# A change to a kernel

A Trainium2 kernel in Tile. Each change is traced through the code before it is run; then its result is given, and at the end why.

## The inputs

From the reference program:

~~~python
D_MODEL = 2048
BATCH = 1
SEQ = 256
DEPTH = 1
MIX_WIDTH = D_MODEL
MLA_V = 128
MLA_HEADS = (MIX_WIDTH // 2) // MLA_V
MLA_NOPE = 128
MLA_ROPE = 64
MLA_QK = MLA_NOPE + MLA_ROPE
Q_LORA = D_MODEL // 4
KV_LORA = D_MODEL // 4
DIFF_V = 128
DIFF_HEADS = (MIX_WIDTH - MLA_HEADS * MLA_V) // DIFF_V
DIFF_QK = 64
DIFF_ROT = DIFF_QK // 4
ROPE_THETA = 500000.0
D_FF = -(-8 * D_MODEL // (3 * 256)) * 256
Q_BLOCK = 128
EPS = 1e-6
IN_SPLITS = (Q_LORA, KV_LORA, MLA_ROPE,
             DIFF_HEADS * 2 * DIFF_QK, DIFF_HEADS * 2 * DIFF_QK, DIFF_HEADS * DIFF_V)
IN_COLS = sum(IN_SPLITS)
kernel_name = "hybrid_mla_diffattn_parallel_heads"
_drawn_inputs = setup_inputs
def setup_inputs(seed: int = 0) -> dict:
    key = jax.random.key(seed)
    ks = jax.random.split(key, 24)
    f = jnp.float32
    def nrm(k, shape, fan_in):
        return jax.random.normal(k, shape, f) * (fan_in ** -0.5)
    def gain(k, n):
        return 1.0 + 0.02 * jax.random.normal(k, (DEPTH, n), f)
    return {
        "x": jax.random.normal(ks[0], (BATCH, SEQ, D_MODEL), f),
        "attn_norm": gain(ks[1], D_MODEL),
        "w_in": nrm(ks[2], (DEPTH, D_MODEL, IN_COLS), D_MODEL),
        "q_latent_norm": gain(ks[3], Q_LORA),
        "w_q_up": nrm(ks[4], (DEPTH, Q_LORA, MLA_HEADS * MLA_QK), Q_LORA),
        "kv_latent_norm": gain(ks[5], KV_LORA),
        "w_kv_up": nrm(ks[6], (DEPTH, KV_LORA, MLA_HEADS * (MLA_NOPE + MLA_V)), KV_LORA),
        "mla_q_norm": gain(ks[7], MLA_QK),
        "mla_k_norm": gain(ks[8], MLA_QK),
        "mla_out_norm": gain(ks[9], MLA_V),
        "diff_q_norm": gain(ks[10], DIFF_QK),
        "diff_k_norm": gain(ks[11], DIFF_QK),
        "lambda_q1": 0.1 * jax.random.normal(ks[12], (DEPTH, DIFF_QK), f),
        "lambda_k1": 0.1 * jax.random.normal(ks[13], (DEPTH, DIFF_QK), f),
        "lambda_q2": 0.1 * jax.random.normal(ks[14], (DEPTH, DIFF_QK), f),
        "lambda_k2": 0.1 * jax.random.normal(ks[15], (DEPTH, DIFF_QK), f),
        "diff_out_norm": gain(ks[16], DIFF_V),
        "w_o": nrm(ks[17], (DEPTH, MIX_WIDTH, D_MODEL), MIX_WIDTH),
        "ffn_norm": gain(ks[18], D_MODEL),
        "w_gate": nrm(ks[19], (DEPTH, D_MODEL, D_FF), D_MODEL),
        "w_up": nrm(ks[20], (DEPTH, D_MODEL, D_FF), D_MODEL),
        "w_down": nrm(ks[21], (DEPTH, D_FF, D_MODEL), D_FF),
    }
def setup_inputs(seed=0):
    import zlib
    import numpy as np
    out = dict(_drawn_inputs(seed))
    spreads = {}
    factors = {'q_latent_norm': 5.683,
     'kv_latent_norm': 3.675,
     'mla_q_norm': 5.163,
     'mla_k_norm': 5.074,
     'mla_out_norm': 4.485,
     'diff_q_norm': 5.651,
     'diff_k_norm': 6.211,
     'lambda_q2': 8.0,
     'diff_out_norm': 6.033,
     'ffn_norm': 4.86}
    for name, (base, spread) in spreads.items():
        noise = np.random.default_rng([zlib.crc32(name.encode()), seed]).standard_normal(out[name].shape)
        drawn = base * np.exp(spread * noise) if base else spread * noise
        out[name] = __import__('jax').numpy.asarray(drawn.astype(out[name].dtype))
    for name, factor in factors.items():
        out[name] = (out[name] * factor).astype(out[name].dtype)
    return out
~~~

## The kernel

This version passes the check below. Parts that the changes do not touch are left out, as marked.

~~~python
import math
from contextlib import ExitStack
import numpy as np
import concourse.bass as bass
import concourse.tile as tile
from concourse import mybir
F32 = mybir.dt.float32
F32R = mybir.dt.float32r
BF16 = mybir.dt.bfloat16
AF = mybir.ActivationFunctionType
ALU = mybir.AluOpType
AX = mybir.AxisListType
P = 128
S = 256
NT = S // P
D = 2048
DFF = 5632
H = 8
NOPE, ROPE, QK = 128, 64, 192
LORA = 512
DQK, DROT = 64, 16
THETA = 500000.0
EPS = 1e-6
LAMBDA_INIT = 0.8 - 0.6 * math.exp(-0.3 * 0)
NEG = -1e38
FFN_COLS = [1024, 1024, 1024, 1024, 1024, 512]
FFN_PARTS = [[0, 1], [2, 3], [4, 5]]
GROUPS = {"ckv": (D, 576), "cq": (D, 512), "dq": (D, 1024), "dk": (D, 1024), "dv": (D, 1024)}
GROUPS |= {"kup": (LORA, 1024), "vup": (LORA, 1024), "qn": (LORA, 1024), "qr": (LORA, 512)}
GROUPS |= {"o0": (D, 1024), "o1": (D, 1024)}
for _g, _c in enumerate(FFN_COLS):
    GROUPS[f"gate{_g}"] = (D, _c)
    GROUPS[f"up{_g}"] = (D, _c)
for _p, _gs in enumerate(FFN_PARTS):
    for _n in range(2):
        GROUPS[f"down{_p}{_n}"] = (sum(FFN_COLS[g] for g in _gs), 1024)
def blocks_of(cols):
    n = -(-cols // 512)
    return [(i * (cols // n), cols // n) for i in range(n)]
GC = {}
# ... lines 41 to 48 left out
NG = _at
CC = {}
# ... lines 51 to 54 left out
NCST = _at
def body(ctx, tc, a):
    nc = tc.nc
    act, dve, pool, pe = nc.scalar, nc.vector, nc.gpsimd, nc.tensor
    const = ctx.enter_context(tc.tile_pool(name="const", bufs=1))
    wsp = ctx.enter_context(tc.tile_pool(name="wsp", bufs=4))
    outer = ctx.enter_context(tc.tile_pool(name="outer", bufs=1))
    wraw = ctx.enter_context(tc.tile_pool(name="wraw", bufs=3))
    small = ctx.enter_context(tc.tile_pool(name="small", bufs=4))
    psA = ExitStack()
    ps = psA.enter_context(tc.tile_pool(name="ps", bufs=1, space=bass.MemoryType.PSUM))
    G = const.tile([P, NG], F32, name="G")
    cst = const.tile([P, NCST], F32, name="cst")
    def g(name, i=None):
        lo, hi = GC[name]
        return G[:, lo:hi] if i is None else G[:, lo + i : lo + i + 1]
    def c(name):
        lo, hi = CC[name]
        return cst[:, lo:hi]
    ident = c("id")
    rot = [0]
    banks = {"at": 1, "acc": 0, "free": 0}
    def bank(kind):
        own = banks["at"] if kind == "acc" else 1 - banks["at"]
        i = 4 * own + banks[kind] % 4
        banks[kind] += 1
        return banks["ps"].tile([P, 512], F32, name="acc" if kind == "acc" else "tr", tag=f"p{i}")
    def change_over():
        banks["at"] ^= 1
        banks["acc"] = banks["free"] = 0
    def acc_tile(wide):
        if "ps" in banks:
            return bank("acc")
        tag, n = "acc", 4
        if wide:
            if rot[0] % 6 >= 4:
                tag, n = "sc", 2
            rot[0] += 1
        return ps.tile([P, 512], F32, name="acc", tag=tag, bufs=n)
    def tr_tile():
        if "ps" in banks:
            return bank("free")
        return ps.tile([P, 512], F32, name="tr", tag="tr", bufs=2)
    def sc_tile():
        return ps.tile([P, 512], F32, name="sc", tag="sc", bufs=2)
    def stream(name, lhs, evac, bg=(), wide=False, pre=None, by=None, defer=False, last=False):
        k, cols = GROUPS[name]
        blocks = blocks_of(cols)
        src = a["w_" + name].rearrange("(t p) f -> t p f", p=P)
        nkc = k // P
        acc = [[acc_tile(wide) for _ in blocks] for _ in range(NT)]
        bg = list(bg)
        slots = NT * (by or nkc)
        done = [0]
        def chunk(parts, tts, blks):
            for tt in tts:
                for kc, hi, lo in parts:
                    xh, xl = lhs(kc, tt)
                    for b0, bn in blks:
                        o = acc[tt][b0 // bn][:, :bn]
                        pe.matmul(o, lhsT=xh, rhs=hi[:, b0 : b0 + bn], start=kc == 0, stop=False)
                        pe.matmul(o, lhsT=xh, rhs=lo[:, b0 : b0 + bn], start=False, stop=False)
                    for b0, bn in blks:
                        o = acc[tt][b0 // bn][:, :bn]
                        pe.matmul(o, lhsT=xl, rhs=hi[:, b0 : b0 + bn], start=False, stop=kc == nkc - 1)
                    upto = len(bg) * min(NT * kc + tt + 1, slots) // slots
                    while done[0] < upto:
                        bg[done[0]]()
                        done[0] += 1
        for t in range(nkc // 2):
            raw = wraw.tile([P, 2, 1024], F32, name="raw")
            wt = src[t].rearrange("p (j f) -> p j f", j=2)
            if pre:
                pre(t, lambda j: nc.sync.dma_start(out=raw[:, j : j + 1, :cols], in_=wt[:, j : j + 1]))
            if not pre or t:
                nc.sync.dma_start(out=raw[:, :, :cols], in_=wt)
            parts = []
            for j in range(2):
                hi = wsp.tile([P, 1024], F32R, name="whi")
                lo = wsp.tile([P, 1024], F32R, name="wlo")
                act.copy(out=hi[:, :cols], in_=raw[:, j, :cols])
                dve.tensor_tensor(
                    out=lo[:, :cols], in0=raw[:, j, :cols], in1=hi[:, :cols].bitcast(F32), op=ALU.subtract
                )
                parts.append((2 * t + j, hi, lo))
                if not (last and t == nkc // 2 - 1):
                    chunk(parts, range(NT), blocks)
                    parts = []
            for tt in range(NT if parts else 0):
                for b in range(len(blocks)):
                    chunk(parts, [tt], [blocks[b]])
                    evac(tt, b, *blocks[b], acc[tt][b][:, : blocks[b][1]])
        if last:
            return None
        if "ps" in banks:
            change_over()
        def finish():
            for tt in range(NT):
                for b, (b0, bn) in enumerate(blocks):
                    evac(tt, b, b0, bn, acc[tt][b][:, :bn])
        if defer:
            return finish
        finish()
    def stream7(name, lhs, order, sums, evac, bg=(), by=2, early=None):
        src = a["w_" + name].rearrange("(t p) f -> t p f", p=P)
        F = ffn["F"]
        bg = list(bg)
        done = [0, 0]
        final = [t for t in order if t in sums][-1]
        lasts = {i: order[-1] if i in (2, 3, 4, 8) else final for i in range(1, 9)}
        assert order[0] not in sums and order[-1] not in sums
        p = {}
        def background():
            done[1] += 1
            while done[0] < min(len(bg), len(bg) * done[1] // (4 * by)):
                bg[done[0]]()
                done[0] += 1
        def product(i, t, parts):
            first = i not in p
            if first:
                p[i] = bank("acc" if i in (2, 3, 4, 8) else "free")
            n = 3 * len(parts)
            k = 0
            for xh, xl, wh, wl in parts:
                for x, w in ((xh, wh), (xh, wl), (xl, wh)):
                    k += 1
                    pe.matmul(p[i], lhsT=x, rhs=w, start=first and k == 1, stop=t == lasts[i] and k == n)
        def cut(hi, lo, in_):
            act.copy(out=hi, in_=in_)
            dve.tensor_tensor(out=lo, in0=in_, in1=hi.bitcast(F32), op=ALU.subtract)
        def pieces():
            return [wsp.tile([P, 1024], F32R, name=n) for n in ("whi", "wlo")]
        def seven(t, raw):
            th = [F.tile([P, 1024], F32R, name=f"th{i}") for i in range(2)]
            tl = [F.tile([P, 1024], F32R, name=f"tl{i}") for i in range(2)]
            b1, b2 = pieces(), pieces()
            T = F.tile([P, 1024], F32, name="T")
# ... lines 192 to 203 left out
            S = [(sums[t][0][:, i], sums[t][1][:, i]) for i in range(4)]
            k1, k2 = 2 * t, 2 * t + 1
            def of(ops, half):
                return tuple(x[:, 512 * half : 512 * half + 512] for x in ops)
            for i, x, w in (
                (1, lhs(k1, 0), of(b1, 0)),
                (2, lhs(k2, 0), of(b2, 0)),
                (3, S[3], of(b2, 1)),
                (5, S[0], of((th[0], tl[0]), 0)),
                (7, S[2], of((th[0], tl[0]), 1)),
                (6, S[1], of((th[1], tl[1]), 0)),
                (4, lhs(k2, 1), of((th[1], tl[1]), 1)),
            ):
                product(i, t, [(*x, *w)])
                if i in (2, 5, 7, 4):
                    background()
        def eight(t, raw):
            w = []
            for j in range(2):
                w.append(pieces())
                cut(*w[j], raw[:, j])
            def part(i, j):
                tt, half = {2: (0, 0), 3: (0, 1), 4: (1, 0), 8: (1, 1)}[i]
                return (*lhs(2 * t + j, tt), *(v[:, 512 * half : 512 * half + 512] for v in w[j]))
            if t != order[-1]:
                for j in range(2):
                    for i in (2, 3, 4, 8):
                        product(i, t, [part(i, j)])
                        if i in (3, 8):
                            background()
            else:
                for i in (2, 3, 4, 8):
                    product(i, t, [part(i, j) for j in range(2)])
                    background()
        u = {}
        for t in order:
            raw = wraw.tile([P, 2, 1024], F32, name="raw")
            nc.sync.dma_start(out=raw, in_=src[t].rearrange("p (j f) -> p j f", j=2))
            if t in sums:
                seven(t, raw)
            else:
                eight(t, raw)
            if t == final:
                u = {i: F.tile([P, 512], F32, name="ev", bufs=6) for i in (2, 3, 4, 8)}
                act.copy(out=u[2], in_=p[1])
                for o, b, x in ((3, 6, 2), (4, 7, 3), (8, 5, 4), (3, 5, 3)):
                    dve.tensor_tensor(out=u[o], in0=p[b], in1=u[x], op=ALU.add)
                for i, tt, b in ((2, 0, 0), (4, 1, 0), (8, 1, 1), (3, 0, 1)) if early else ():
                    early(tt, b, u[i])
        assert done[0] == len(bg)
        change_over()
        for i, tt, b in ((2, 0, 0), (3, 0, 1), (4, 1, 0), (8, 1, 1)):
            evac(tt, b, p[i], u[i])
    def sums7(name, hi, lo):
        F = ffn["F"]
        parts = [F.tile([P, 4, P], F32R, name=name + x) for x in "hl"]
        def f():
            h = F.tile([P, 2, S], F32, name="h", tag="ev", bufs=6)
            c = F.tile([P, 4, P], F32, name="hc", tag="ev", bufs=6)
            dve.tensor_tensor(out=h, in0=hi.bitcast(F32), in1=lo.bitcast(F32), op=ALU.add)
            a11, a12, a21, a22 = h[:, 0, :P], h[:, 1, :P], h[:, 0, P:], h[:, 1, P:]
            for o, in0, in1, op in (
                (0, a21, a22, ALU.add), (2, a11, a21, ALU.subtract),
                (1, c[:, 0], a11, ALU.subtract), (3, a12, c[:, 1], ALU.subtract),
            ):
                dve.tensor_tensor(out=c[:, o], in0=in0, in1=in1, op=op)
            act.copy(out=parts[0], in_=c)
            dve.tensor_tensor(out=parts[1], in0=c, in1=parts[0].bitcast(F32), op=ALU.subtract)
        return parts, f
    def rstd_of(ss, n, r):
        shape = list(r.shape)
        dve.tensor_scalar(out=ss, in0=ss, scalar1=1.0 / n, scalar2=EPS, op0=ALU.mult, op1=ALU.add)
        e = neghalf
        for d in shape[1:-1]:
            e = e.unsqueeze(1)
        pool.tensor_tensor(out=r, in0=ss, in1=e.to_broadcast(shape), op=ALU.pow)
        return r
    def rstd_tile(name, shape):
        return small.tile(shape, F32, name=name, tag=name, bufs=1)
    def nop():
        pass
    def both(f, h):
        def run():
            f()
            h()
        return run
    flip = [0]
    def copy(out, in_, scale=None):
        flip[0] ^= 1
        if flip[0]:
            act.activation(out=out, in_=in_, func=AF.Copy, scale=1.0 if scale is None else scale)
        elif scale is None:
            dve.tensor_copy(out=out, in_=in_)
        else:
            dve.tensor_scalar(out=out, in0=in_, scalar1=scale, scalar2=None, op0=ALU.mult)
    def split(hi, lo, in_, gain):
        act.activation(out=hi, in_=in_, func=AF.Copy, scale=gain)
        dve.scalar_tensor_tensor(
            out=lo, in0=in_, scalar=gain, in1=hi.bitcast(F32), op0=ALU.mult, op1=ALU.subtract
        )
    neghalf = const.tile([P, 1], F32, name="neghalf")
    pool.memset(neghalf, -0.5)
    warm = const.tile([P, 1], F32, name="warm")
    act.activation(out=warm, in_=neghalf, func=AF.Exp)
    zeros = wsp.tile([P, 512], BF16, name="zeros", tag="wlo")
    dve.memset(zeros, 0.0)
    idle = tr_tile()
    for _ in range(10):
        pe.matmul(idle, lhsT=zeros[:, :P], rhs=zeros, start=True, stop=True)
    A = ExitStack()
    att = A.enter_context(tc.tile_pool(name="att", bufs=1))
    def nat8(name):
        return att.tile([P, NT, 1024], F32, name=name, tag="nat8", bufs=3)
    def nat4(name):
        return att.tile([P, NT, 512], F32, name=name, tag="nat4", bufs=2)
    def squares():
        return att.tile([P, 512], F32, name="sq", tag="sq", bufs=2)
    xth = [outer.tile([P, 8, S], F32R, name=f"xth{i}", tag=f"xth{i}") for i in range(2)]
    xtl = [outer.tile([P, 8, S], F32R, name=f"xtl{i}", tag=f"xtl{i}") for i in range(2)]
    xt = [att.tile([P, n], F32, name=f"xt{i}", tag="nat8", bufs=3) for i, n in enumerate((16 + 6 * S, 8 * S, 2 * S))]
    def x_at(kc):
        i, k0 = (0, 0) if kc < 6 else (1, 6) if kc < 14 else (2, 14)
        at = (16 if i == 0 else 0) + (kc - k0) * S
        return xt[i], at
    def x_load(kc, n):
        tile_, at = x_at(kc)
        lead = 16 if kc == 0 else 0
        nc.sync.dma_start(
            out=tile_[:, at - lead : at + n * S], in_=a["xT"][:, 16 + kc * S - lead : 16 + (kc + n) * S]
        )
    def x_piece(t, first_raw):
# ... lines 335 to 340 left out
        for kc in (2 * t, 2 * t + 1):
            if t == 0:
                x_load(kc, 1)
                first_raw(kc)
            tile_, at = x_at(kc)
            split(xth[kc // 8][:, kc % 8], xtl[kc // 8][:, kc % 8], tile_[:, at : at + S], xt[0][:, kc : kc + 1])
    def x_lhs(kc, tt):
        sl = slice(tt * P, (tt + 1) * P)
        return xth[kc // 8][:, kc % 8, sl], xtl[kc // 8][:, kc % 8, sl]
    x_v = a["x"].rearrange("(t p) d -> p t d", p=P)
    rx = small.tile([P, NT], F32, name="rx", bufs=1)
    ssx4 = small.tile([P, NT, 2], F32, name="ssx4", bufs=1)
    xn = {}
    def xn_load(q):
        def f():
            xn[q] = nat8("xn")
            nc.scalar.dma_start(out=xn[q], in_=x_v[:, :, q * 1024 : (q + 1) * 1024])
        return f
    def x_stat(q):
        def f():
            for tt in range(NT):
                junk = att.tile([P, 1024], BF16, name="junk", tag="sq", bufs=2)
                act.activation(out=junk, in_=xn[q][:, tt], func=AF.Square, accum_out=ssx4[:, tt, q : q + 1])
        return f
    rx2 = small.tile([P, NT], F32, name="rx2", bufs=1)
    def x_rstd():
        ssx = small.tile([P, NT], F32, name="ssx", bufs=1)
        dve.tensor_reduce(out=ssx, in_=ssx4, axis=AX.X, op=ALU.add)
        rstd_of(ssx, D, rx)
    def norms():
        dve.tensor_tensor(out=rx2, in0=rx, in1=rx, op=ALU.mult)
        lkv[3]()
        lq[3]()
    def scales():
        lkv[4]()
        lq[4]()
    mask = const.tile([P, 2 * P], BF16, name="mask")
    gqk = const.tile([P, 1], F32, name="gqk")
    gd = const.tile([P, 1], F32, name="gd")
    dout = const.tile([P, 1], F32, name="dout")
    neglam = const.tile([P, 1], F32, name="neglam")
    tabs = {}
    def make_constants():
        pool.memset(mask[:, :P], 0.0)
        dve.tensor_copy(out=mask[:, P:], in_=c("mask"))
        dve.tensor_tensor(out=gqk, in0=g("mq"), in1=g("mk"), op=ALU.mult)
# ... lines 387 to 391 left out
        lp = small.tile([P, 2, 64], F32, name="lp", bufs=1)
        dve.tensor_tensor(out=lp[:, 0], in0=g("lq1"), in1=g("lk1"), op=ALU.mult)
        dve.tensor_tensor(out=lp[:, 1], in0=g("lq2"), in1=g("lk2"), op=ALU.mult)
        ls = small.tile([P, 2], F32, name="ls", bufs=1)
        dve.tensor_reduce(out=ls, in_=lp, axis=AX.X, op=ALU.add)
        le = small.tile([P, 2], F32, name="le", bufs=1)
# ... lines 398 to 400 left out
    def make_tables(*names):
        def f():
            for name in names:
                make_table(name)
        def make_table(name):
# ... lines 406 to 408 left out
            C = const.tile([P, NT, r], F32, name="C" + name)
            T = const.tile([P, NT, r], F32, name="T" + name)
# ... lines 411 to 421 left out
    def rope(x, name, tt, n, r):
        C, T = tabs[name]
        h = r // 2
        t1, t2 = (squares()[:, : n * r].rearrange("p (n r) -> p n r", r=r) for _ in range(2))
        dve.tensor_tensor(out=t1, in0=x, in1=C[:, tt].unsqueeze(1).to_broadcast([P, n, r]), op=ALU.mult)
        dve.tensor_tensor(
            out=t2[:, :, :h], in0=x[:, :, h:], in1=T[:, tt, :h].unsqueeze(1).to_broadcast([P, n, h]), op=ALU.mult
        )
        dve.tensor_tensor(
            out=t2[:, :, h:], in0=x[:, :, :h], in1=T[:, tt, h:].unsqueeze(1).to_broadcast([P, n, h]), op=ALU.mult
        )
        dve.tensor_tensor(out=x, in0=t1, in1=t2, op=ALU.add)
# ... lines 434 to 448 left out
    def evac_scaled(dst, r=None):
        def f(tt, b, b0, bn, acc):
            copy(dst[:, tt, b0 : b0 + bn], acc, None if r is None else r[:, tt : tt + 1])
        return f
    lat = {}
    def latent(name, x, gain):
        ss = small.tile([P, NT], F32, name="ss" + name, bufs=1)
        T = outer.tile([P, 2, 4, S], F32R, name="T" + name, tag="T" + name)
# ... lines 457 to 459 left out
        def stat():
            for tt in range(NT):
                sq = squares()
                act.activation(out=sq[:, :LORA], in_=x[:, tt, :LORA], func=AF.Square, accum_out=ss[:, tt : tt + 1])
        def norm():
            dve.tensor_tensor(out=ss, in0=ss, in1=rx2, op=ALU.mult)
            rstd_of(ss, LORA, r)
        def scale():
            dve.tensor_tensor(out=r, in0=r, in1=rx, op=ALU.mult)
            dve.tensor_tensor(out=r2, in0=r, in1=r, op=ALU.mult)
        def tr(i):
            def f():
                t = tr_tile().rearrange("p (j s) -> p j s", j=2)
                for j in range(2):
                    for tt in range(NT):
                        cc = 2 * i + j
                        pe.transpose(
                            out=t[:, j, tt * P : (tt + 1) * P], in_=x[:, tt, cc * P : (cc + 1) * P], identity=ident
                        )
                for j in range(2):
                    cc = 2 * i + j
                    split(T[:, 0, cc], T[:, 1, cc], t[:, j], g(gain, cc))
            return f
        return [stat, tr(0), tr(1), norm, scale]
    def lat_lhs(name):
        def f(kc, tt):
            T = lat[name][0]
            sl = slice(tt * P, (tt + 1) * P)
            return T[:, 0, kc, sl], T[:, 1, kc, sl]
        return f
    kr = att.tile([P, NT, ROPE], F32, name="kr")
    sskp = small.tile([P, NT], F32, name="sskp", bufs=1)
    def kpe():
        for tt in range(NT):
            sl = slice(LORA, LORA + ROPE)
            act.activation(out=kr[:, tt], in_=ckvn[:, tt, sl], func=AF.Copy, scale=rx[:, tt : tt + 1])
            sq = squares()
            act.activation(out=sq[:, :ROPE], in_=kr[:, tt], func=AF.Square, accum_out=sskp[:, tt : tt + 1])
            rope(kr[:, tt : tt + 1], "mk", tt, 1, ROPE)
# ... lines 499 to 502 left out
    kn, vn = nat8("kn"), outer.tile([P, NT, 1024], F32, name="vn", tag="low0")
    qn, qr = nat8("qn"), nat4("qr")
    k8 = nat4("k8")
    qTn = att.tile([P, H, S], F32, name="qTn")
    qTr = att.tile([P, H // 2, S], F32, name="qTr")
    kTn = att.tile([P, H, S], F32, name="kTn")
    kTr = att.tile([P, H // 2, S], F32, name="kTr")
    def late(f):
        return lambda *z: f()(*z)
    def heads_T(dst, x, gain, i):
        def f():
            t = tr_tile().rearrange("p (j s) -> p j s", j=2)
            for j in range(2):
                for tt in range(NT):
                    hh = 2 * i + j
                    pe.transpose(
                        out=t[:, j, tt * P : (tt + 1) * P], in_=x[:, tt, hh * P : (hh + 1) * P], identity=ident
                    )
            copy(dst[:, 2 * i : 2 * i + 2], t, gain)
        return f
    def k_prep():
        rk = {}
        def stat(tt):
            def f():
                ss = small.tile([P, H], F32, name="ssk")
                sumsq(ss, kn[:, tt], H)
                dve.tensor_scalar(
                    out=ss, in0=ss, scalar1=lat["ckv"][2][:, tt : tt + 1], scalar2=sskp[:, tt : tt + 1],
                    op0=ALU.mult, op1=ALU.add,
                )
                r = rstd_of(ss, QK, rstd_tile(f"rk{tt}", [P, H]))
                rk[tt] = r
            return f
        def scale(tt):
            def f():
                r = rk[tt]
                rl = rstd_tile(f"rkl{tt}", [P, H])
                dve.tensor_scalar(out=rl, in0=r, scalar1=lat["ckv"][1][:, tt : tt + 1], scalar2=None, op0=ALU.mult)
                v = kn[:, tt].rearrange("p (h d) -> p h d", h=H)
                dve.tensor_tensor(out=v, in0=v, in1=rl.unsqueeze(2).to_broadcast([P, H, NOPE]), op=ALU.mult)
                dve.tensor_tensor(
                    out=k8[:, tt].rearrange("p (h d) -> p h d", h=H),
                    in0=kr[:, tt].unsqueeze(1).to_broadcast([P, H, ROPE]),
                    in1=r.unsqueeze(2).to_broadcast([P, H, ROPE]),
                    op=ALU.mult,
                )
# ... lines 549 to 555 left out
    def q_prep():
        def stat0(tt):
            def f():
                ssq[tt] = small.tile([P, H], F32, name=f"ssq{tt}", bufs=1)
                sumsq(ssq[tt], qn[:, tt], H)
            return f
        def stat(tt):
            def f():
                ss = ssq[tt]
                s2 = small.tile([P, H], F32, name="ssq2")
                sumsq(s2, qr[:, tt], H)
                dve.tensor_tensor(out=ss, in0=ss, in1=s2, op=ALU.add)
                dve.tensor_scalar(out=ss, in0=ss, scalar1=lat["cq"][2][:, tt : tt + 1], scalar2=None, op0=ALU.mult)
                sq_mla[tt] = rstd_of(ss, QK, rstd_tile(f"rq{tt}", [P, H]))
            return f
        def turn(tt):
            def f():
                r = sq_mla[tt]
                dve.tensor_scalar(
                    out=r, in0=r, scalar1=lat["cq"][1][:, tt : tt + 1], scalar2=QK**-0.5, op0=ALU.mult, op1=ALU.mult
                )
                rope(qr[:, tt].rearrange("p (h d) -> p h d", h=H), "mq", tt, H, ROPE)
            return f
# ... lines 579 to 589 left out
    sums = {n: att.tile([P, NT, H], F32, name="sums" + n) for n in ("m", "d")}
# ... lines 591 to 608 left out
    def softmax(t, scale, out, total):
        m = small.tile([P, NT], F32, name="m", bufs=6)
# ... lines 611 to 622 left out
        b = small.tile([P, NT], F32, name="b", bufs=6)
# ... lines 624 to 632 left out
    def transposed(p, dst):
        t = tr_tile()
        for i in range(3):
            pe.transpose(out=t[:, i * P : (i + 1) * P], in_=p[:, i * P : (i + 1) * P], identity=ident)
        copy(dst, t[:, : 3 * P])
    def attend(pT, v, h, dst):
        o = tr_tile()
        vh = slice(h * P, (h + 1) * P)
        pe.matmul(o[:, :P], lhsT=pT[:, :P], rhs=v[:, 0, vh], start=True, stop=True)
        pe.matmul(o[:, P : 2 * P], lhsT=pT[:, P : 2 * P], rhs=v[:, 0, vh], start=True, stop=False)
        pe.matmul(o[:, P : 2 * P], lhsT=pT[:, 2 * P : 3 * P], rhs=v[:, 1, vh], start=False, stop=True)
        copy(dst[:, :, vh], o[:, : 2 * P].rearrange("p (t d) -> p t d", t=NT))
    def probs():
        return att.tile([P, 3 * P], F32, name="p", tag="p", bufs=4)
    def mla_pair(g2):
# ... lines 648 to 666 left out
        def second():
            for h in heads:
                pT = att.tile([P, 3 * P], F32, name="pT", tag="pT", bufs=2)
                transposed(st[h], pT)
                st[h] = pT
        def third():
            for h in heads:
                attend(st[h], vn, h, onat["m"])
        return first, second, third
    def skewed(heads):
        n = len(heads[0])
        out = []
        for i in range(len(heads) + n - 1):
            at = [heads[i - k][k] if 0 <= i - k < len(heads) else None for k in range(n)]
            first = [f for f in (at[0], at[n - 1]) if f]
            out += [both(*first)] if len(first) == 2 else first
            out += [f for f in at[n - 2 : 0 : -1] if f]
        return out
    def o_prep(n, gain, tags):
        fac = {}
        def stat(i):
            def f():
                hs = slice(4 * i, 4 * i + 4)
                ss = small.tile([P, NT, 4], F32, name="sso")
                for tt in range(NT):
                    sumsq(ss[:, tt], onat[n][:, tt, 512 * i : 512 * i + 512], 4)
                r = small.tile([P, NT, 4], F32, name="ro")
                dve.reciprocal(out=r, in_=sums[n][:, :, hs])
                dve.tensor_tensor(out=ss, in0=ss, in1=r, op=ALU.mult)
                dve.tensor_tensor(out=ss, in0=ss, in1=r, op=ALU.mult)
                fac[i] = rstd_of(ss, P, rstd_tile(f"fo{n}{i}", [P, NT, 4])), r
            return f
        def scale(i):
            def f():
                f2, r = fac[i]
                dve.tensor_tensor(out=f2, in0=f2, in1=r, op=ALU.mult)
                for tt in range(NT):
                    v = onat[n][:, tt, 512 * i : 512 * i + 512].rearrange("p (h d) -> p h d", h=4)
                    dve.tensor_tensor(
                        out=v, in0=v, in1=f2[:, tt].unsqueeze(2).to_broadcast([P, 4, P]), op=ALU.mult
                    )
            return f
        def tr(i):
            def f():
                if i == 0:
                    oth[n] = outer.tile([P, H, S], F32R, name="oth" + n, tag=tags[0])
                    otl[n] = outer.tile([P, H, S], F32R, name="otl" + n, tag=tags[1])
                t = tr_tile().rearrange("p (j s) -> p j s", j=2)
                for j in range(2):
                    for tt in range(NT):
                        hh = 2 * i + j
                        pe.transpose(
                            out=t[:, j, tt * P : (tt + 1) * P],
                            in_=onat[n][:, tt, hh * P : (hh + 1) * P],
                            identity=ident,
                        )
                split(oth[n][:, 2 * i : 2 * i + 2], otl[n][:, 2 * i : 2 * i + 2], t, gain)
            return f
        return [stat(0), scale(0), tr(0), tr(1), stat(1), scale(1), tr(2), tr(3)]
    dqT = outer.tile([P, H, S], F32, name="dqT", tag="low1")
    dkT = att.tile([P, H, S], F32, name="dkT")
    sq_diff = [None, None]
    def diff_prep(name, x, dst):
        is_q = name == "dq"
        rd = {}
        def stat(tt):
            def f():
                ss = small.tile([P, 2 * H], F32, name="ssd")
                sumsq(ss, x[:, tt], 2 * H)
                rd[tt] = rstd_of(ss, DQK, rstd_tile(f"r{name}{tt}", [P, 2 * H]))
            return f
        def turn(tt):
            def f():
                r = rd[tt]
                v = x[:, tt].rearrange("p (n d) -> p n d", d=DQK)
                if is_q:
                    dve.tensor_scalar(out=r, in0=r, scalar1=DQK**-0.5, scalar2=None, op0=ALU.mult)
                    sq_diff[tt] = r
                else:
                    dve.tensor_tensor(out=v, in0=v, in1=r.unsqueeze(2).to_broadcast([P, 2 * H, DQK]), op=ALU.mult)
                rope(v[:, :, :DROT], name, tt, 2 * H, DROT)
            return f
        return [stat(0), stat(1), turn(0), turn(1), *[heads_T(dst, x, gd if is_q else None, i) for i in range(4)]]
    dqn = nat8("dqn")
    onat["m"] = nat8("onm")
    mla = skewed([mla_pair(i) for i in range(H // 2)])
    stream("dq", x_lhs, evac_scaled(dqn, rx), bg=[*qp[2:4], nop, both(*qp[6:8]), qp[4], qp[5], nop, both(*qp[8:10]), nop, both(*qp[10:]), *mla[:7]])
    dkn = nat8("dkn")
    dqp, om = diff_prep("dq", dqn, dqT), o_prep("m", g("mout"), ("Tckv", "Tcq"))
    bg = [*dqp[:2], mla[7], *dqp[2:4], *mla[8:], om[0], om[4], nop, both(*dqp[4:6]), om[1], om[5], nop, both(*dqp[6:])]
    bg += [nop, both(*om[2:4]), nop, nop]
    stream("dk", x_lhs, evac_scaled(dkn, rx), bg=bg)
    dpT = [att.tile([P, 4, 3 * P], F32, name=f"dpT{i}", tag=("qTn", "kTn")[i]) for i in range(2)]
    s1 = att.tile([P, NT, H], F32, name="s1")
    def diff_head(h):
        st = {}
        def both():
            ts = [sc_tile() for _ in range(2)]
            scores([(ts[m], [(dqT[64 * m : 64 * m + 64, h], dkT[64 * m : 64 * m + 64, h])]) for m in range(2)])
            for m in range(2):
                p = st[m] = probs()
                tot = sums["d"] if m == 0 else s1
                i = 2 * h + m
                softmax(ts[m], [sq_diff[tt][:, i : i + 1] for tt in range(NT)], p, [tot[:, tt, h : h + 1] for tt in range(NT)])
        def second():
            p0, p1 = st[0], st[1]
            r1 = small.tile([P, NT], F32, name="r1", bufs=6)
            dve.reciprocal(out=r1, in_=s1[:, :, h])
            dve.scalar_tensor_tensor(
                out=r1, in0=r1, scalar=neglam, in1=sums["d"][:, :, h], op0=ALU.mult, op1=ALU.mult
            )
            for qb in range(NT):
                sl = slice(P * qb, P * (2 * qb + 1))
                dve.scalar_tensor_tensor(
                    out=p0[:, sl], in0=p1[:, sl], scalar=r1[:, qb : qb + 1], in1=p0[:, sl], op0=ALU.mult, op1=ALU.add
                )
        def third():
            transposed(st[0], dpT[h // 4][:, h % 4])
        return both, second, third
    dvn = outer.tile([P, NT, 1024], F32, name="dvn", tag="xtl1")
    diff = skewed([diff_head(h) for h in range(H)])
    dkp = diff_prep("dk", dkn, dkT)
    stream("dv", x_lhs, evac_scaled(dvn, rx), bg=[*dkp[:2], nop, nop, nop, dkp[2], nop, nop, dkp[3], nop, both(*om[6:8]), nop, nop, nop, nop, nop, nop, nop, both(*dkp[4:6]), nop, both(*dkp[6:]), *diff[:-1]])
    onat["d"] = nat8("ond")
    def diff_av(h):
        return lambda: attend(dpT[h // 4][:, h % 4], dvn, h, onat["d"])
    def o_lhs(kc, tt):
        n = "m" if kc < H else "d"
        sl = slice(tt * P, (tt + 1) * P)
        return oth[n][:, kc % H, sl], otl[n][:, kc % H, sl]
    ss2 = small.tile([P, NT, 4], F32, name="ss2", bufs=1)
    ffn = {}
    def open_ffn():
        A.close()
        F = ffn["F"] = ctx.enter_context(tc.tile_pool(name="F", bufs=1))
        x2 = ffn["x2"] = F.tile([P, NT, D], F32, name="x2")
        nc.scalar.dma_start(out=x2, in_=x_v)
    def o_evac(n):
        def f(tt, b, b0, bn, acc):
            F, x2 = ffn["F"], ffn["x2"]
            sl = slice(n * 1024 + b0, n * 1024 + b0 + bn)
            dve.tensor_tensor(out=x2[:, tt, sl], in0=acc, in1=x2[:, tt, sl], op=ALU.add)
            junk = F.tile([P, 512], F32, name="junk", tag="ev", bufs=6)
            act.activation(out=junk, in_=x2[:, tt, sl], func=AF.Square, accum_out=ss2[:, tt, 2 * n + b : 2 * n + b + 1])
        return f
    od = o_prep("d", dout, ("xth0", "xtl0"))
    def h_prep(n):
        def tr(i):
            def f():
                t = tr_tile().rearrange("p (j s) -> p j s", j=2)
                for j in range(2):
                    for tt in range(NT):
                        kc = 8 * n + 2 * i + j
                        pe.transpose(
                            out=t[:, j, tt * P : (tt + 1) * P], in_=x2[:, tt, kc * P : (kc + 1) * P], identity=ident
                        )
                for j in range(2):
                    kc = 2 * i + j
                    split(hth[n][:, kc], htl[n][:, kc], t[:, j], g("ffn", 8 * n + kc))
            return f
        return [tr(i) for i in range(4)]
    av = [diff_av(h) for h in range(H)]
    bg = [nop, both(*av[:2]), diff[-1], nop, both(*av[2:4]), od[0], nop, both(*av[4:6]), od[1], nop, both(*av[6:]), od[4], both(*od[2:4]), od[5], nop, both(*od[6:])]
    stream("o0", o_lhs, o_evac(0), bg=[*bg, open_ffn], by=8)
    F, x2 = ffn["F"], ffn["x2"]
    hth = [outer.tile([P, 8, S], F32R, name="hth0", tag="low0"), outer.tile([P, 8, S], F32R, name="hth1", tag="xth1")]
    htl = [outer.tile([P, 8, S], F32R, name="htl0", tag="low1"), outer.tile([P, 8, S], F32R, name="htl1", tag="xtl1")]
    h_sums, f_sums, make_h = {}, {}, []
    for t in (2, 4, 6):
        sl = slice(2 * t % 8, 2 * t % 8 + 2)
        h_sums[t], f = sums7(f"h{t}", hth[t // 4][:, sl], htl[t // 4][:, sl])
        make_h.append(f)
    psA.close()
    banks["ps"] = ctx.enter_context(tc.tile_pool(name="ps8", bufs=1, space=bass.MemoryType.PSUM))
    stream("o1", o_lhs, o_evac(1), bg=[nop, both(*h_prep(0)[:2]), nop, both(*h_prep(0)[2:]), make_h[0]], wide=True)
    ssf = small.tile([P, NT], F32, name="ssf", bufs=1)
    dve.tensor_reduce(out=ssf, in_=ss2, axis=AX.X, op=ALU.add)
    rf = rstd_of(ssf, D, rstd_tile("rf", [P, NT]))
    for f in h_prep(1):
        f()
    def h_lhs(kc, tt):
        sl = slice(tt * P, (tt + 1) * P)
        return hth[kc // 8][:, kc % 8, sl], htl[kc // 8][:, kc % 8, sl]
    out_v = a["out"].rearrange("(t p) d -> p t d", p=P)
    for part, gs in enumerate(FFN_PARTS):
        fh = [outer.tile([P, 8, S], F32R, name=f"fh{i}", tag=("Tckv", "Tcq")[i]) for i in range(2)]
        fl = [outer.tile([P, 8, S], F32R, name=f"fl{i}", tag=("xth0", "xtl0")[i]) for i in range(2)]
        at = 0
        bg, make_f = [] if part else make_h[1:], []
        for gi in gs:
            held = {}
            def gate_evac(tt, b, b0, bn, acc):
                t = held[tt, b] = F.tile([P, 512], F32, name="sg", bufs=4)
                act.activation(out=t, in_=acc, func=AF.Silu, scale=rf[:, tt : tt + 1])
            def up_evac(tt, b, b0, bn, acc):
                t = held[tt, b]
                dve.scalar_tensor_tensor(
                    out=t, in0=acc, scalar=rf[:, tt : tt + 1], in1=t, op0=ALU.mult, op1=ALU.mult
                )
            def ff_T(tt, b, t, c0):
                def f():
                    p = tr_tile()
                    for j in range(4):
                        pe.transpose(out=p[:, j * P : (j + 1) * P], in_=t[:, j * P : (j + 1) * P], identity=ident)
                    pv = p.rearrange("p (j s) -> p j s", j=4)
                    sl = slice(tt * P, (tt + 1) * P)
                    hi = fh[c0 // 8][:, c0 % 8 : c0 % 8 + 4, sl]
                    act.copy(out=hi, in_=pv)
                    dve.tensor_tensor(
                        out=fl[c0 // 8][:, c0 % 8 : c0 % 8 + 4, sl], in0=pv, in1=hi.bitcast(F32), op=ALU.subtract
                    )
                return f
            def gate_add(tt, b, acc, u):
                t = held[tt, b] = F.tile([P, 512], F32, name="sg", bufs=4)
                dve.tensor_tensor(out=t, in0=acc, in1=u, op=ALU.add)
                act.activation(out=t, in_=t, func=AF.Silu, scale=rf[:, tt : tt + 1])
            def up_add(tt, b, acc, u):
                dve.tensor_tensor(out=u, in0=acc, in1=u, op=ALU.add)
                up_evac(tt, b, 0, 0, u)
            if FFN_COLS[gi] == 1024:
                stream7(f"gate{gi}", h_lhs, range(8), h_sums, gate_add, bg=bg)
                stream7(f"up{gi}", h_lhs, range(8), h_sums, up_add, bg=make_f, by=8)
                make_f = []
            else:
                stream(f"gate{gi}", h_lhs, gate_evac, bg=bg, wide=True)
                stream(f"up{gi}", h_lhs, up_evac, bg=make_f, wide=True)
                make_f = []
            if gi == gs[0]:
                for t in (1, 3):
                    f_sums[t], f = sums7(f"f{t}", fh[0][:, 2 * t : 2 * t + 2], fl[0][:, 2 * t : 2 * t + 2])
                    make_f.append(f)
            bg = []
            for b in range(FFN_COLS[gi] // 512):
                bg += [nop, both(*(ff_T(tt, b, held[tt, b], at // P + 4 * b) for tt in range(NT)))]
            at += FFN_COLS[gi]
        def f_lhs(kc, tt):
            sl = slice(tt * P, (tt + 1) * P)
            return fh[kc // 8][:, kc % 8, sl], fl[kc // 8][:, kc % 8, sl]
        for n in range(2):
            def down_evac(tt, b, b0, bn, acc):
                sl = slice(n * 1024 + b0, n * 1024 + b0 + bn)
                dve.tensor_tensor(out=x2[:, tt, sl], in0=acc, in1=x2[:, tt, sl], op=ALU.add)
                if part == len(FFN_PARTS) - 1:
                    nc.sync.dma_start(out=out_v[:, tt, sl], in_=x2[:, tt, sl])
            def down_early(tt, b, u):
                sl = slice(n * 1024 + 512 * b, n * 1024 + 512 * b + 512)
                dve.tensor_tensor(out=x2[:, tt, sl], in0=u, in1=x2[:, tt, sl], op=ALU.add)
            def down_add(tt, b, acc, u):
                down_evac(tt, b, 512 * b, 512, acc)
            if part == len(FFN_PARTS) - 1 and n == 1:
                stream(f"down{part}{n}", f_lhs, down_evac, last=True)
            else:
                order = [0, 2, 1, 4, 3, 5, 6, 7][: GROUPS[f"down{part}{n}"][0] // 256]
                stream7(f"down{part}{n}", f_lhs, order, f_sums, down_add, bg=() if n else bg, early=down_early)
def _tables():
    pos = np.arange(S, dtype=np.float32)
    cst = np.zeros((P, NCST), np.float32)
    def put(name, v):
        cst[:, CC[name][0] : CC[name][1]] = v
    put("id", np.eye(P, dtype=np.float32))
    put("mask", np.where(np.arange(P)[None, :] <= np.arange(P)[:, None], 0.0, NEG))
    for cn, sn, r in (("cm", "sm", ROPE), ("cd", "sd", DROT)):
        freqs = np.float32(1.0) / np.power(np.float32(THETA), np.arange(0, r, 2, dtype=np.float32) / np.float32(r))
        ang = (pos[:, None] * freqs[None, :].astype(np.float32)).astype(np.float32)
        cos, sin = np.cos(ang), np.sin(ang)
        both = lambda u, v: np.concatenate([u, v], 1).reshape(NT, P, r).transpose(1, 0, 2).reshape(P, NT * r)
        put(cn, both(cos, cos))
        put(sn, both(-sin, sin))
    rot = (np.arange(P) % DQK < DROT)[:, None]
    put("m16", np.where(rot, 0.0, 1.0))
    put("n16", np.where(rot, 1.0, 0.0))
    return cst
def _packed(w, cols):
    w = w[:, cols]
    k, n = w.shape
    return np.ascontiguousarray(w.reshape(k // 256, 2, P, n).transpose(0, 2, 1, 3)).reshape(k // 2, 2 * n)
def _laid_out(i):
# ... lines 944 to 947 left out
    G = np.zeros((P, NG), np.float32)
    def put(name, v):
        G[:, GC[name][0] : GC[name][1]] = v
# ... lines 951 to 968 left out
    w = np.asarray(i["w_in"])[0]
    arrays["w_ckv"] = _packed(w, slice(LORA, 2 * LORA + ROPE))
    arrays["w_cq"] = _packed(w, slice(0, LORA))
    at = 2 * LORA + ROPE
    for n in ("dq", "dk", "dv"):
        arrays["w_" + n] = _packed(w, slice(at, at + 1024))
        at += 1024
    w = np.asarray(i["w_q_up"])[0].reshape(LORA, H, QK)
    arrays["w_qn"] = _packed(w[:, :, :NOPE].reshape(LORA, -1), slice(None))
    arrays["w_qr"] = _packed(w[:, :, NOPE:].reshape(LORA, -1), slice(None))
    w = np.asarray(i["w_kv_up"])[0].reshape(LORA, H, NOPE + P)
    arrays["w_kup"] = _packed(w[:, :, :NOPE].reshape(LORA, -1), slice(None))
    arrays["w_vup"] = _packed(w[:, :, NOPE:].reshape(LORA, -1), slice(None))
    w = np.asarray(i["w_o"])[0]
    for n in range(2):
        arrays[f"w_o{n}"] = _packed(w, slice(n * 1024, (n + 1) * 1024))
    at = 0
    wg, wu = np.asarray(i["w_gate"])[0], np.asarray(i["w_up"])[0]
    for gi, cols in enumerate(FFN_COLS):
        arrays[f"w_gate{gi}"] = _packed(wg, slice(at, at + cols))
        arrays[f"w_up{gi}"] = _packed(wu, slice(at, at + cols))
        at += cols
    w = np.asarray(i["w_down"])[0]
    at = 0
    for p, gs in enumerate(FFN_PARTS):
        rows = sum(FFN_COLS[gi] for gi in gs)
        for n in range(2):
            arrays[f"w_down{p}{n}"] = _packed(w[at : at + rows], slice(n * 1024, (n + 1) * 1024))
        at += rows
    return arrays
def kernel(**inputs):
    import concourse.bacc as _bacc
    from concourse.bass_utils import run_bass_kernel_spmd as _run
    arrays = _laid_out(inputs)
    nc = _bacc.Bacc("TRN2", target_bir_lowering=False, num_devices=1)
    aps = {
        n: nc.dram_tensor(f"in_{n}", v.shape, mybir.dt.from_np(v.dtype), kind="ExternalInput").ap()
        for n, v in arrays.items()
    }
    aps["out"] = nc.dram_tensor("out_0", (S, D), F32, kind="ExternalOutput").ap()
# ... lines 1009 to 1014 left out
~~~

## The check

Each version is built for the chip and then run in the instruction-level simulator with its race detector on. The run must end, and the outputs must be finite and agree with the reference within bounds. A version can fail by a data race, a semaphore race, a deadlock, NaN or inf, wrong values, a read of memory that it has not written, or a refusal by the build. The simulator fills memory that was never written with NaN and refuses most reads of bytes that still belong to an earlier tile. Tile gives a tile its slot at its first write; tiles of one tag take their slots in the order in which the code first writes them, while other ready work may be reordered; a deadlock over slots is found when the kernel is built.

## Change 1, to the kernel above

~~~diff
--- before.py
+++ after.py
@@ -155,6 +155,8 @@
         if defer:
             return finish
         finish()
+    def add_to(out, in_):
+        pool.dma_start(out=out, in_=in_, accum_op=ALU.add)
     def stream7(name, lhs, order, sums, evac, bg=(), by=2, early=None):
         src = a["w_" + name].rearrange("(t p) f -> t p f", p=P)
         F = ffn["F"]
@@ -235,7 +237,7 @@
                 for i in (2, 3, 4, 8):
                     product(i, t, [part(i, j) for j in range(2)])
                     background()
-        u = {}
+        U = None
         for t in order:
             raw = wraw.tile([P, 2, 1024], F32, name="raw")
             nc.sync.dma_start(out=raw, in_=src[t].rearrange("p (j f) -> p j f", j=2))
@@ -244,22 +246,27 @@
             else:
                 eight(t, raw)
             if t == final:
-                u = {i: F.tile([P, 512], F32, name="ev", bufs=6) for i in (2, 3, 4, 8)}
-                act.copy(out=u[2], in_=p[1])
-                for o, b, x in ((3, 6, 2), (4, 7, 3), (8, 5, 4), (3, 5, 3)):
-                    dve.tensor_tensor(out=u[o], in0=p[b], in1=u[x], op=ALU.add)
-                for i, tt, b in ((2, 0, 0), (4, 1, 0), (8, 1, 1), (3, 0, 1)) if early else ():
-                    early(tt, b, u[i])
+                U = [F.tile([P, 1024], F32, name="ev", bufs=2) for _ in range(NT)]
+                u = {2: U[0][:, :512], 3: U[0][:, 512:], 4: U[1][:, :512], 8: U[1][:, 512:]}
+                for o, b in ((2, 1), (3, 6), (4, 7), (8, 5)):
+                    act.copy(out=u[o], in_=p[b])
+                for o, x in ((3, 2), (4, 3), (3, 8), (8, 4)):
+                    add_to(u[o], u[x])
+                if early:
+                    early(U)
         assert done[0] == len(bg)
         change_over()
+        t = [F.tile([P, 1024], F32, name="sg", bufs=3) for _ in range(NT)]
         for i, tt, b in ((2, 0, 0), (3, 0, 1), (4, 1, 0), (8, 1, 1)):
-            evac(tt, b, p[i], u[i])
+            act.copy(out=t[tt][:, 512 * b : 512 * b + 512], in_=p[i])
+        return [evac(tt, t[tt], U[tt]) for tt in range(NT)]
     def sums7(name, hi, lo):
         F = ffn["F"]
         parts = [F.tile([P, 4, P], F32R, name=name + x) for x in "hl"]
         def f():
-            h = F.tile([P, 2, S], F32, name="h", tag="ev", bufs=6)
-            c = F.tile([P, 4, P], F32, name="hc", tag="ev", bufs=6)
+            hc = F.tile([P, 1024], F32, name="hc", tag="T")
+            h = hc[:, :512].rearrange("p (j s) -> p j s", j=2)
+            c = hc[:, 512:].rearrange("p (j s) -> p j s", j=4)
             dve.tensor_tensor(out=h, in0=hi.bitcast(F32), in1=lo.bitcast(F32), op=ALU.add)
             a11, a12, a21, a22 = h[:, 0, :P], h[:, 1, :P], h[:, 0, P:], h[:, 1, P:]
             for o, in0, in1, op in (
@@ -806,7 +813,7 @@
             F, x2 = ffn["F"], ffn["x2"]
             sl = slice(n * 1024 + b0, n * 1024 + b0 + bn)
             dve.tensor_tensor(out=x2[:, tt, sl], in0=acc, in1=x2[:, tt, sl], op=ALU.add)
-            junk = F.tile([P, 512], F32, name="junk", tag="ev", bufs=6)
+            junk = F.tile([P, 1024], F32, name="junk", tag="ev", bufs=2)[:, :512]
             act.activation(out=junk, in_=x2[:, tt, sl], func=AF.Square, accum_out=ss2[:, tt, 2 * n + b : 2 * n + b + 1])
         return f
     od = o_prep("d", dout, ("xth0", "xtl0"))
@@ -856,13 +863,14 @@
         for gi in gs:
             held = {}
             def gate_evac(tt, b, b0, bn, acc):
-                t = held[tt, b] = F.tile([P, 512], F32, name="sg", bufs=4)
-                act.activation(out=t, in_=acc, func=AF.Silu, scale=rf[:, tt : tt + 1])
+                t = held[tt] = F.tile([P, 1024], F32, name="sg", bufs=3)
+                act.activation(out=t[:, :512], in_=acc, func=AF.Silu, scale=rf[:, tt : tt + 1])
+            def times(tt, t, in_):
+                dve.scalar_tensor_tensor(
+                    out=t, in0=in_, scalar=rf[:, tt : tt + 1], in1=t, op0=ALU.mult, op1=ALU.mult
+                )
             def up_evac(tt, b, b0, bn, acc):
-                t = held[tt, b]
-                dve.scalar_tensor_tensor(
-                    out=t, in0=acc, scalar=rf[:, tt : tt + 1], in1=t, op0=ALU.mult, op1=ALU.mult
-                )
+                times(tt, held[tt][:, :bn], acc)
             def ff_T(tt, b, t, c0):
                 def f():
                     p = tr_tile()
@@ -876,28 +884,29 @@
                         out=fl[c0 // 8][:, c0 % 8 : c0 % 8 + 4, sl], in0=pv, in1=hi.bitcast(F32), op=ALU.subtract
                     )
                 return f
-            def gate_add(tt, b, acc, u):
-                t = held[tt, b] = F.tile([P, 512], F32, name="sg", bufs=4)
-                dve.tensor_tensor(out=t, in0=acc, in1=u, op=ALU.add)
-                act.activation(out=t, in_=t, func=AF.Silu, scale=rf[:, tt : tt + 1])
-            def up_add(tt, b, acc, u):
-                dve.tensor_tensor(out=u, in0=acc, in1=u, op=ALU.add)
-                up_evac(tt, b, 0, 0, u)
+            def gate_add(tt, t, u):
+                held[tt] = t
+                add_to(t, u)
+                return lambda: act.activation(out=t, in_=t, func=AF.Silu, scale=rf[:, tt : tt + 1])
+            def up_add(tt, t, u):
+                add_to(u, t)
+                g1 = held[tt]
+                return lambda: times(tt, g1, u)
             if FFN_COLS[gi] == 1024:
-                stream7(f"gate{gi}", h_lhs, range(8), h_sums, gate_add, bg=bg)
-                stream7(f"up{gi}", h_lhs, range(8), h_sums, up_add, bg=make_f, by=8)
+                silu = stream7(f"gate{gi}", h_lhs, range(8), h_sums, gate_add, bg=bg, by=3)
+                make_f = [nop, nop, nop, nop, *silu, nop, nop, nop, *make_f, nop, nop]
+                bg = [nop] * 5 + stream7(f"up{gi}", h_lhs, range(8), h_sums, up_add, bg=make_f, by=6)
                 make_f = []
             else:
                 stream(f"gate{gi}", h_lhs, gate_evac, bg=bg, wide=True)
                 stream(f"up{gi}", h_lhs, up_evac, bg=make_f, wide=True)
-                make_f = []
+                bg, make_f = [], []
             if gi == gs[0]:
                 for t in (1, 3):
                     f_sums[t], f = sums7(f"f{t}", fh[0][:, 2 * t : 2 * t + 2], fl[0][:, 2 * t : 2 * t + 2])
                     make_f.append(f)
-            bg = []
             for b in range(FFN_COLS[gi] // 512):
-                bg += [nop, both(*(ff_T(tt, b, held[tt, b], at // P + 4 * b) for tt in range(NT)))]
+                bg += [nop, both(*(ff_T(tt, b, held[tt][:, 512 * b : 512 * b + 512], at // P + 4 * b) for tt in range(NT)))]
             at += FFN_COLS[gi]
         def f_lhs(kc, tt):
             sl = slice(tt * P, (tt + 1) * P)
@@ -906,18 +915,20 @@
             def down_evac(tt, b, b0, bn, acc):
                 sl = slice(n * 1024 + b0, n * 1024 + b0 + bn)
                 dve.tensor_tensor(out=x2[:, tt, sl], in0=acc, in1=x2[:, tt, sl], op=ALU.add)
+                nc.sync.dma_start(out=out_v[:, tt, sl], in_=x2[:, tt, sl])
+            def down_early(U):
+                for tt in range(NT):
+                    add_to(x2[:, tt, n * 1024 : n * 1024 + 1024], U[tt])
+            def down_add(tt, t, u):
+                sl = slice(n * 1024, n * 1024 + 1024)
+                add_to(x2[:, tt, sl], t)
                 if part == len(FFN_PARTS) - 1:
-                    nc.sync.dma_start(out=out_v[:, tt, sl], in_=x2[:, tt, sl])
-            def down_early(tt, b, u):
-                sl = slice(n * 1024 + 512 * b, n * 1024 + 512 * b + 512)
-                dve.tensor_tensor(out=x2[:, tt, sl], in0=u, in1=x2[:, tt, sl], op=ALU.add)
-            def down_add(tt, b, acc, u):
-                down_evac(tt, b, 512 * b, 512, acc)
+                    pool.dma_start(out=out_v[:, tt, sl], in_=x2[:, tt, sl])
             if part == len(FFN_PARTS) - 1 and n == 1:
                 stream(f"down{part}{n}", f_lhs, down_evac, last=True)
             else:
                 order = [0, 2, 1, 4, 3, 5, 6, 7][: GROUPS[f"down{part}{n}"][0] // 256]
-                stream7(f"down{part}{n}", f_lhs, order, f_sums, down_add, bg=() if n else bg, early=down_early)
+                stream7(f"down{part}{n}", f_lhs, order, f_sums, down_add, bg=() if n else bg, by=3, early=down_early)
 def _tables():
     pos = np.arange(S, dtype=np.float32)
     cst = np.zeros((P, NCST), np.float32)
~~~

### Trace

1. The hunks in order.
- `add_to`: new GpSimd DMA with `accum_op=ALU.add`; every use is SBUF to SBUF.
- `stream7`, `U = None`: replaces the dict `u`.
- `stream7` at `t == final`: two `[P, 1024]` tiles, tag `ev`, bufs 2; ScalarE copies p[1], p[6], p[7], p[5] into their halves; four accumulating DMAs; `early(U)`.
- `stream7` end: two `[P, 1024]` tiles, tag `sg`, bufs 3; copies of p[2], p[3], p[4], p[8]; `evac` results are returned.
- `sums7`: `h` and `c` become halves of one tile `hc`, tag `T`, pool `F` (bufs 1).
- `o_evac`: `junk` is `[P, 1024]`, tag `ev`, bufs 2.
- `gate_evac`, `up_evac`: `held[tt]`, tag `sg`, bufs 3; new helper `times`.
- `gate_add`, `up_add`: accumulate by DMA, return deferred closures.
- Group loop: `silu` goes into the up stream's `bg`, `times` into the next stream's `bg`; `by` changes.
- `ff_T` reads halves of `held[tt]`.
- Down: `down_early` and `down_add` by DMA into `x2`; store from GpSimd; `by=3`.

2. Is the accumulating DMA legal? The Trainium skill, "DMA: Bandwidth & Descriptors", ties per-element accumulate to the GpSimd queue, and `pool` is `nc.gpsimd`. Both operands are fp32 SBUF slices of `U`, `t` or `x2`; no PSUM operand reaches a DMA, since each bank is first copied by `act.copy`. The same page warns that an accumulate beside another access of the same bytes loses a write. Every operand is a pool tile, and Tile draws the read and write dependencies between them, so the chain is waited on.

3. Do the sums agree? Old: u2 = p1, u3 = p1+p6, u4 = p1+p6+p7, u8 = p1+p6+p7+p5, then u3 = p1+p6+p5. New start: u2 = p1, u3 = p6, u4 = p7, u8 = p5. Pair (3,2): u3 = p6+p1. Pair (4,3): u4 = p7+p6+p1. Pair (3,8): u3 = p6+p1+p5, with u8 still p5. Pair (8,4): u8 = p5+p7+p6+p1. All four match. The layout `U[0] = [u2|u3]`, `U[1] = [u4|u8]` matches `t[tt][:, 512*b:]` for (2,0,0), (3,0,1), (4,1,0), (8,1,1).

4. Is every `bg` entry run? For `order = range(8)` and sums {2,4,6}, `seven` calls `background()` 4 times and `eight` 4 times, 32 calls in all. The threshold is `4*by`: 12 for gate and down, 24 for up. The last down part has 1536 rows, order [0,2,1,4,3,5], 24 calls against 12. The assert `done[0] == len(bg)` holds. In gate0, `bg = make_h[1:]` of length 2 runs at calls 6 and 12. `make_h[1]` (sums for t=4) comes before call 17, and `make_h[2]` before t=6.

5. Tag `T` with one slot. `hc` is written and read wholly inside `f()`, then released. Gate0 call 6 falls in t=1, an `eight`; call 12 ends `seven(2)`, after its `T` is allocated. The lines that use `T` in `seven` are left out, so its last read is not traced here.

6. Tag `sg`, three slots, first group. Before the FFN nothing uses `sg`. At the end of `gate0`:
`t = [F.tile([P, 1024], F32, name="sg", bufs=3) for _ in range(NT)]`
gives G0 and G1, first written by the `act.copy` lines; they take slots 0 and 1. `gate_add` sets `held[tt] = t`. After the `add_to(t, u)` in `gate_add`, their later accesses are the Silu in up0's background, `times(tt, g1, u)`, and the `ff_T` transposes. With gate1's `bg = [nop]*5 + [times0, times1] + [nop, both, nop, both]`, these last two kinds run in gate1's background.

7. End of `up0`. The same line makes two more `sg` tiles, A0 and A1. Copies of p[2] and p[3] write A0, which takes slot 2. Copies of p[4] and p[8] write A1, which needs a free slot. G0 and G1 are both still live. Four tiles of the tag are wanted against bufs 3. Does one free up in time?

8. A0's only reader is `add_to(u, t)` in `up_add(0, A0, U[0])`. That DMA reads A0 and accumulates into `U[0]`. It depends on the copies of p[2] and p[3] and on the u-chain of step 3, none of which needs A1. Tile's scheduler may place this DMA ahead of A1's first write, though the code writes it later: a tag keeps the code order of first writes, and this DMA is none of the tag's first writes and does not touch A1. After it A0 is released, and A1 takes slot 2. `up_add(1, A1, U[1])` then reads A1. The suspected cycle closes on `add_to(u, t)` being A0's last access.

9. End of `gate1`. G0' and G1' need two slots. A1 was released after its DMA. G0 and G1 are released after `times` and the `ff_T` transposes, at gate1 calls up to 12. `ff_T` takes `bank("free")` after `change_over`, in the bank set that up0's p[2,3,4,8] held; these wait on A1's copies, which step 8 frees. With bufs 1 per tag `p{i}`, the `ff_T` tiles take turns in the same four free tags as p[1,5,6,7] of `seven`. Length 11, threshold 12: entry k runs at call ⌈12(k+1)/11⌉, so times0 at 7, times1 at 8, `both` index 8 at call 10, index 10 at call 12. Calls 9 to 12 lie inside `seven(2)`.

10. Free banks in gate1's `seven(2)`. The order is p1 (free 0), p2, call 9, p3, p5 (free 1), call 10. Call 10 runs two `ff_T`, taking free 2 and 3. Then p7 takes free 4, tag index 0, the tag of p1. p1 accumulates until `final` = 6, and is read only then by `act.copy(out=u[2], in_=p[1])`. p7's first write needs that single slot at t=2.

11. Can reordering break this? p1's release needs its products at t=4 and t=6. p7's product at t=2 reads `th[0]`, `tl[0]`, tiles of pool `F` with bufs 1 under names `th0`, `tl0`. `seven(4)` needs those slots, which wait on p7's product. p1 at t=4 uses `b1` only, so it could in principle run ahead. The `wsp` tags have four slots: `seven(2)`'s b1, b2 release, but `wraw` has three slots, and raw(4) is held until `th` of t=4 is made from it (lines left out). A second cycle is on printed lines. p6 takes free 5, the tag of p5. p5 at t=4 reads `th0` of t=4, which needs `th0` of t=2 released. That needs p7's product at t=2. Call 11 (after p7) is a nop; call 12 takes free 6 and 7, so that pair is harmless. p6 at t=2 reads `th1`, and needs p5 released, which needs p5 at t=6 and so `th0` of t=6, and so p7 at t=2 and t=4.

12. All therefore hangs on p1 finishing first. p1 at t=6 needs b1 of t=6 from raw(6). Raw tiles are first written in order, with three slots. raw(4) stays held for `th` of t=4 if `th` derives from raw; raw(3), raw(5) can pass. `whi` tiles are first written in order: b2 of t=2 feeds p2, p3 and releases. b2 of t=4 releases too, but `T` has one slot and the ordering of `T`, `th` and `b1` lies in unseen lines. `th1` of t=2 is held by p6, and p6 waits on p5 at t=6. If b1 of t=6 needs nothing behind `th`, p1 ends, `U` needs `ev` slots freed by `times`, p7 runs, p5 ends, p6 runs. `T` of t=4 must feed `th0` and `th1`; `th1` of t=4 waits on p6 at t=2, so `T` of t=4, serving both, stays held, and `th0` of t=6 cannot form from a new `T`. This last link rests partly on unseen lines.

13. Weighing. The old `by=2` ended `bg` at call 8, before `seven(2)`; `by=3` moves `ff_T` into it, so p7 and p6 collide with live banks p1 and p5. The escape needs deep reordering through single-slot tiles and is unlikely. The `sg` shortage closes only by reordering and is a second route to the same class. Space growth in `F` is small: `ev` plus `sg` stay at 20 KiB. The forecast is a slot deadlock found at build.

Verdict before the run: it deadlocks (chance of passing: 6 in 100).

### Result

The version deadlocked.

~~~text
DeadlockException: Deadlock detected!
Tile tr_4277 (needed by I-4278, InstMatmult from kernel.py::183) is waiting for a slot of tag 'p5' of pool 'ps8' (bufs=1); all of that tag's slots are held by tr_4255.
Tile T_4419 (needed by I-4420, InstTensorTensor from kernel.py::194) is waiting for a slot of tag 'T' (without tag= or offset=, a tile's tag is its name) of pool 'F' (bufs=1); all of that tag's slots are held by T_4342.
Tile th1_4335 (needed by I-4352, InstTensorCopy from kernel.py::185) is waiting for a slot of tag 'th1' (without tag= or offset=, a tile's tag is its name) of pool 'F' (bufs=1); all of that tag's slots are held by th1_4226.
Tile whi_4506 (needed by I-4508, InstTensorCopy from kernel.py::185) is waiting for a slot of tag 'whi' (without tag= or offset=, a tile's tag is its name) of pool 'wsp' (bufs=4); all of that tag's slots are held by whi_4377, whi_4381, whi_4464, whi_4468.
Tile raw_4576 (needed by I-4577, InstDMACopy from kernel.py::243) is waiting for a slot of tag 'raw' (without tag= or offset=, a tile's tag is its name) of pool 'wraw' (bufs=3); all of that tag's slots are held by raw_4409, raw_4504, raw_4542.
If the tiles on a line above must be live at the same time, raise bufs= for their tag or give some of them another tag.
  line 1020, in kernel: with tile.TileContext(nc) as tc:
~~~

## Trying a fix

Steps 9 to 12 found it: `tr_4277` is p6 at t=2, `tr_4255` is p5; `th1_4226` belongs to t=2, `th1_4335` and `T_4342` to t=4, `T_4419` to t=6. The four `ff_T` tiles must precede `seven`; down's `by=3` repeats the slip.

~~~diff
--- before.py
+++ after.py
@@ -894,5 +894,5 @@
                 return lambda: times(tt, g1, u)
             if FFN_COLS[gi] == 1024:
-                silu = stream7(f"gate{gi}", h_lhs, range(8), h_sums, gate_add, bg=bg, by=3)
+                silu = stream7(f"gate{gi}", h_lhs, range(8), h_sums, gate_add, bg=bg)
                 make_f = [nop, nop, nop, nop, *silu, nop, nop, nop, *make_f, nop, nop]
                 bg = [nop] * 5 + stream7(f"up{gi}", h_lhs, range(8), h_sums, up_add, bg=make_f, by=6)
@@ -929,5 +929,5 @@
             else:
                 order = [0, 2, 1, 4, 3, 5, 6, 7][: GROUPS[f"down{part}{n}"][0] // 256]
-                stream7(f"down{part}{n}", f_lhs, order, f_sums, down_add, bg=() if n else bg, by=3, early=down_early)
+                stream7(f"down{part}{n}", f_lhs, order, f_sums, down_add, bg=() if n else bg, early=down_early)
 def _tables():
     pos = np.arange(S, dtype=np.float32)
~~~

The default `by=2` ends the background at call 8, inside the second `eight`. With 11 entries, `times` falls at calls 5 and 6 and the `ff_T` pairs at 7 and 8. Then p1, p5, p7 and p6 take four different free tags. No buffer grows. The remaining risks are three `sg` slots, where A1 needs the DMA that reads A0 moved ahead, and a fault in the accumulating DMAs that the build stop hid. Chance of passing: 82 in 100.

The patched version passed the check.

The run confirms that without the two `by=3` lines the deadlock is gone, and that three `sg` slots suffice once reordered. The version was not run on a chip. The patch cures the fault for the check and gives up the change's spreading of background over 12 calls in gate and down. "must precede `seven`" is too strong: in `gate1`, after t=6 would do too. No run tested the down hunk alone, so it is not proven.

## Why change 1 failed

`seven` keeps p1, p5, p7 and p6 live until `final`, which fits where they fall on the four different free tags, and `bank` picks a tag by `banks[kind] % 4`, whoever holds it. Here the `ff_T` pair at call 10 took two turns between p5 and p7, so p6 fell on p5's tag. These points follow from the code. That p5 in turn waits on p6, through `T` and `th1`, is read from the message, since the lines that use `T` are left out. Before the change `by=2` ran the four-entry list's `ff_T` pairs at calls 4 and 8, before the first `seven`.

On a chip. The build stops while the instructions are being ordered, so no program exists and nothing reaches a chip.

The trace in hindsight. Steps 9 and 10 decided it, and step 11 added p6; their counts hold on recount.

Step 11's "raw(4) is held until `th` of t=4 is made from it" rested on left-out lines and is likely false for `th1`: th1_4335 still waits, while the holders are raw_4409 (t=6), raw_4504 and raw_4542, both likely of `up1`.

Step 11's "A second cycle is on printed lines" is false too. The lines it cites lead from p6 to p5 and on to p7, and nothing there leads back to p6; only the link through `T` in step 12 does.

Step 12's link through `T` also rested partly on left-out lines; the message fits it, with `T_4419` waiting for `T_4342` and `th1_4335` for `th1_4226`. The message lists no waiter on `p4`, so p7 likely got p1's slot and only the p5/p6 pair locks. Step 12's "All therefore hangs on p1 finishing first" and its "p5 ends, p6 runs" are therefore likely false: p1 ended, and p5 still could not.

The message lists no `sg` waiter, which supports step 8 for the end of `up0`. The patched version keeps `bufs=3` and the same order of `sg` writes and passed, which supports it for the later groups too.

To carry over. When a change alters the pacing or length of a background list whose entries take PSUM banks from a rotating counter, compute the call at which each entry runs. Then check that it does not shift a long-lived accumulator onto a tag held by a tile whose release waits, directly or through other tiles, on that same accumulator. A tag that is merely still held only makes the new tile wait.
